# A change to a kernel

A Trainium2 kernel in raw Bass. Each change is traced through the code before it is run; then its result is given, and at the end why.

## The inputs

From the reference program:

~~~python
D_MODEL = 1024
BATCH = 1
SEQ = 256
DEPTH = 2
GRID_W = 64
CTX_LEN = 256
HEAD_DIM = 64
MIX_WIDTH = D_MODEL
FOURIER_GROUPS = 4
FOURIER_WIDTH = MIX_WIDTH // 4
FOURIER_GROUP_DIM = FOURIER_WIDTH // FOURIER_GROUPS
GQA_HEADS = (MIX_WIDTH // 2) // HEAD_DIM
GQA_KV_HEADS = GQA_HEADS // 4
NA_HEADS = (MIX_WIDTH // 4) // HEAD_DIM
NA_WIN_H = 8
NA_WIN_W = 16
Q_BLOCK = 128
ROPE_THETA = 10000.0
ROPE_PAIRS_PER_AXIS = HEAD_DIM // 4
D_FF = 256 * math.ceil(8 * D_MODEL / 3 / 256)
N_BRANCHES = 3
N_MOD = 9
EPS = 1e-6
GQA_Q_WIDTH = GQA_HEADS * HEAD_DIM
GQA_KV_WIDTH = GQA_KV_HEADS * HEAD_DIM
NA_WIDTH = NA_HEADS * HEAD_DIM
PROJ_SPLITS = tuple(int(v) for v in np.cumsum([FOURIER_WIDTH, GQA_Q_WIDTH, GQA_KV_WIDTH, GQA_KV_WIDTH, NA_WIDTH, NA_WIDTH, NA_WIDTH]))
IN_PROJ_WIDTH = PROJ_SPLITS[-1] + N_BRANCHES * D_MODEL
kernel_name = "hybrid_gated_mixer_dit_block"
_drawn_inputs = setup_inputs
def setup_inputs(seed: int = 0) -> dict:
    key = jax.random.key(seed)
    ks = jax.random.split(key, 24)
    f32 = jnp.float32
    L, D = DEPTH, D_MODEL
    def w(k, shape, fan_in, gain=1.0):
        return (gain * fan_in ** -0.5) * jax.random.normal(k, shape, f32)
    def g(k, shape):
        return 1.0 + 0.02 * jax.random.normal(k, shape, f32)
    return {
        "x": jax.random.normal(ks[0], (BATCH, SEQ, D), f32),
        "c": jax.random.normal(ks[1], (BATCH, D), f32),
        "ctx": jax.random.normal(ks[2], (BATCH, CTX_LEN, D), f32),
        "c_ctx": jax.random.normal(ks[3], (D,), f32),
        "mod_w": w(ks[4], (L, D, N_MOD * D), D, 0.5),
        "mod_b": 0.01 * jax.random.normal(ks[5], (L, N_MOD * D), f32),
        "norm_ffn1": g(ks[6], (L, D)),
        "ffn1_w_in": w(ks[7], (L, D, 2 * D_FF), D),
        "ffn1_w_out": w(ks[8], (L, D_FF, D), D_FF),
        "norm_mix": g(ks[9], (L, D)),
        "w_in": w(ks[10], (L, D, IN_PROJ_WIDTH), D),
        "q_norm": g(ks[11], (L, HEAD_DIM)),
        "k_norm": g(ks[12], (L, HEAD_DIM)),
        "na_rpb": 0.1 * jax.random.normal(ks[13], (L, NA_HEADS, 2 * NA_WIN_H - 1, 2 * NA_WIN_W - 1), f32),
        "w_fourier": w(ks[14], (L, FOURIER_WIDTH, D), FOURIER_WIDTH),
        "w_gqa_out": w(ks[15], (L, GQA_Q_WIDTH, D), GQA_Q_WIDTH),
        "w_na_out": w(ks[16], (L, NA_WIDTH, D), NA_WIDTH),
        "w_o": w(ks[17], (L, D, D), D),
        "norm_ffn2": g(ks[18], (L, D)),
        "ffn2_w_in": w(ks[19], (L, D, 2 * D_FF), D),
        "ffn2_w_out": w(ks[20], (L, D_FF, D), D_FF),
        "final_norm": g(ks[21], (D,)),
    }
def setup_inputs(seed=0):
    import zlib
    import numpy as np
    out = dict(_drawn_inputs(seed))
    spreads = {}
    factors = {'mod_b': 5.071,
     'norm_ffn1': 8.0,
     'norm_mix': 8.0,
     'q_norm': 8.0,
     'k_norm': 8.0,
     'na_rpb': 8.0,
     'norm_ffn2': 8.0,
     'final_norm': 2.756}
    for name, (base, spread) in spreads.items():
        noise = np.random.default_rng([zlib.crc32(name.encode()), seed]).standard_normal(out[name].shape)
        drawn = base * np.exp(spread * noise) if base else spread * noise
        out[name] = __import__('jax').numpy.asarray(drawn.astype(out[name].dtype))
    for name, factor in factors.items():
        out[name] = (out[name] * factor).astype(out[name].dtype)
    return out
~~~

## The kernel

This version passes the check below. Parts that the changes do not touch are left out, as marked.

~~~python
from contextlib import ExitStack
import numpy as np
import concourse.bass as bass
from concourse import mybir
F32 = mybir.dt.float32
F32R = mybir.dt.float32r
ALU = mybir.AluOpType
ACT = mybir.ActivationFunctionType
AX_X = mybir.AxisListType.X
P = 128
D = 1024
DC = D // P
SEQ = 256
CTX = 256
TOK = SEQ + CTX
TT = SEQ // P
DEPTH = 2
GRID_W = 64
ROWS = SEQ // GRID_W
HD = 64
KV_HEADS = 2
GQA_CHUNKS = 4
NA_HEADS = 4
WIN_H, WIN_W = 8, 16
D_FF = 2816
FH = D_FF // P // 2
FW = 256
FG = 64
N_MOD = 9
MODC = N_MOD * DC
# ... lines 31 to 33 left out
MG = 512
MK = 4
MGC = MG // P
N_START = 4
RING = 4
LO_SPLIT = 4
U_GAP = 16
V_MODB, V_N1, V_NM, V_N2, V_FIN, V_C, V_CC, V_QN, V_KN, V_ROWS = 0, 72, 80, 88, 96, 104, 112, 120, 121, 122
class Phase:
    def __init__(self, plan, steps, kd, w=None):
        self.nu, self.steps, self.kd = len(kd), steps, kd
        self.w = w or [1] * len(kd)
        self.g0 = plan["g"]
# ... lines 47 to 50 left out
    def at(self, j, c, i=0, per=0):
        q = self.nu * c + j
        slot = (self.g0 + q) % RING
        if self.steps == 1:
            same = [self.w[jj] for jj in range(j + 1) if (j - jj) % RING == 0]
            return slot, self.g0 + q, self.base[slot] + 16 * sum(same)
        turns = self.nu * per // RING
        return slot, self.g0 + q + self.nu * per * i, self.base[slot] + 16 * self.w[j] * (q // RING + 1 + turns * i)
def build(nc, t, out):
    ctx = ExitStack()
    sem = {}
    def S(name):
        if name not in sem:
            sem[name] = ctx.enter_context(nc.semaphore(name))
        return sem[name]
    def place(st, name, shape, dt=F32):
        return st.enter_context(nc.sbuf_tensor(name, shape, dt))
# ... lines 68 to 75 left out
    FFN_IN, FFN_OUT = [8, 8], [6, 5]
    phases = {}
# ... lines 78 to 86 left out
    order = list(phases)
# ... lines 88 to 91 left out
    def norm_tokens(k):
        return TOK if k < 5 else SEQ
    BG_PARTS = {(0, 1): {("in", 0): 5, ("out", 0): 4, ("in", 1): 5, ("out", 1): 2}, (0, 2): {("in", 0): 4, ("in", 1): 4},
# ... lines 95 to 101 stand in the diff
        first = N_START * MG + s * WIDE
        parts, at = [], 0
        while at < WIDE:
            l, col = divmod(first + at, N_COLS)
            n = min(WIDE - at, N_COLS - col)
            parts.append((at, l, col, n))
# ... lines 108 to 119 left out
    def between(l):
        nk0, nk1, nq0, nq1, nv0, nv1 = (("head", FILL0 + i) for i in range(6))
        g0, g1, g2 = (("gate", j) for j in range(3))
# ... lines 123 to 136 left out
    u_hi = sb("u_hi", [P, DC, TOK], F32R)
    u_lo = sb("u_lo", [P, DC, TOK], F32R)
# ... lines 139 to 145 left out
    tmp = sb("tmp", [P, 4, TOK])
    mod_part = sb("mod_part", [P, MG])
    ident = sb("ident", [P, P])
# ... lines 149 to 152 left out
    vec = sb("vec", [P, DEPTH, V_ROWS])
    sil = sb("sil", [P, DC, 32])
    modcol = sb("modcol", [P, DEPTH, 2, MODC])
    colA = sb("colA", [P, 6, 2, DC])
    colB = sb("colB", [P, 6, 2, DC])
    colG = sb("colG", [P, 6, 2, DC])
    eps_col = sb("eps_col", [P, 1])
    shift_sum = sb("shift_sum", [P, 2, 2])
# ... lines 161 to 167 left out
    with ExitStack() as st:
# ... lines 169 to 173 left out
        mod_w = place(st, "mod_w", [P, 2, WIDE])
# ... lines 175 to 182 left out
    with ExitStack() as st:
        tok_rows = place(st, "tok_rows", [P, 2 * TT, D])
        mod_first = place(st, "mod_first", [P, N_START, DC, MG])
# ... lines 186 to 188 left out
    with ExitStack() as st:
        cat_hi = place(st, "cat_hi", [P, DC, TOK], F32R)
        cat_lo = place(st, "cat_lo", [P, DC, TOK], F32R)
        with ExitStack() as st2:
# ... lines 193 to 195 left out
            bias = place(st2, "bias", [P, TT, NA_HEADS, SEQ])
# ... lines 197 to 214 left out
    def y_cols(d):
        return tmp[:].rearrange("p a (b n) -> p (a b) n", n=SEQ)[:, d, :].rearrange("p a n -> p (a n)")
    def head_sq(c, n):
# ... lines 218 to 226 stand in the diff
    const_loaded = S("const_loaded")
    def wait(eng, s, value):
# ... lines 229 to 238 stand in the diff
        elif n - lo == 1:
            body(lo)
    def bodies(eng, n, body, mods, peel=False):
# ... lines 242 to 246 left out
    def finished(ph, j, c, i=0, per=0):
        return ph.at(j, c, i, per)[1] + 1
    def ffn_step(l, f, half):
        return ((2 * l + f - 1) * 2 + half) * FH
    def out_step(l, f, half=0):
# ... lines 252 to 257 left out
    def phase_of(k):
        l, w = divmod(k, 3)
        return phases[((l, 1, "in", 0), (l, "head"), (l, 2, "in", 0))[w]]
    def bodies_of_mods(l, f, part, half):
        parts = BG_PARTS.get((l, f), {})
        if (part, half) not in parts:
# ... lines 264 to 272 left out
    def first_bank(k):
        l, w = divmod(k, 3)
        return 0 if w == 1 else 2 * (ffn_step(l, (1, 0, 2)[w], 0) % 2)
# ... lines 276 to 279 left out
    def first_operand(k, v, cols=slice(0, SEQ)):
        if v:
            return u_hi[:, :, SEQ:TOK], u_lo[:, :, SEQ:TOK]
        return tuple(a[:, :, cols] for a in first_x(k))
# ... lines 284 to 289 left out
    def u_lo_of(k):
        return lo_half(norm_tokens(k), u_hi, u_lo)
# ... lines 292 to 297 left out
    def _(sp):
        sp.dma_start(ident[:], t["c_ident"]).then_inc(ident_loaded, 16)
        sp.dma_start(vec_rows[:], t["vec_rows"]).then_inc(vec_loaded, 16)
        for s in range(2):
            rows = (t["x"], t["ctx"])[s]
# ... lines 303 to 314 stand in the diff
                load(phases[order[0]], [(0, P, 0, DC, t["ffn1_w_in"][0].rearrange("(k p) c -> p k c", p=P)[:, :, col:col + P])], j, c, 0, 2)
        load_first(0)
# ... lines 317 to 319 left out
        for G in range(2, N_START):
            load_first(G)
        for key in order:
            ph = phases[key]
            l = key[0]
            if len(key) == 4:
                _, f, part, half = key
                w = t[f"ffn{f}_w_in"][l] if part == "in" else t[f"ffn{f}_w_out"][l]
                w = w.rearrange("(k p) c -> p k c", p=P)
                if part == "in":
                    def body(i, steps=2):
                        for c in range(steps):
                            if ph.g0 == 0 and isinstance(i, int) and i == 0:
                                continue
# ... lines 334 to 340 stand in the diff
                        for c in range(2):
                            for j in range(2):
                                k0, n = half * FH + j * FFN_OUT[0], FFN_OUT[j]
                                load(ph, [(0, P, 0, n, w[:, k0:k0 + n, bass.ds(c * P + i * (2 * P), P)])], j, c, i, 2)
                    turns(sp, DC // 2, body)
            elif key[1] == "head":
                w = t["w_in"][l].rearrange("(k p) c -> p k c", p=P)
                for idx, (kind, col) in enumerate(HEAD):
                    if kind == "q":
                        srcs = [(0, P, 0, DC, w[:, :, COL_Q + HD * h:COL_Q + HD * h + HD]) for h in (col, col + GQA_CHUNKS)]
                        slot, g, _ = ph.at(idx, 0)
                        wait(sp, S("w_lo_ready"), (g - RING + 1) * 2)
                        for up in (0, 1):
                            sp.dma_start(w_raw[:, slot, :, HD * up:HD * up + HD], srcs[up][4]).then_inc(w_loaded[slot], 16)
                    else:
                        load(ph, [(0, P, 0, DC, w[:, :, col:col + P])], idx, 0)
            elif key[1] == "gate":
# ... lines 358 to 361 left out
                def body(i):
                    for j in range(3):
                        load(ph, [(0, P, 0, DC, w[:, :, bass.ds(COL_GATE + j * D + i * P, P)])], j, 0, i, 1)
                    cols = bass.ds(i * P, P)
                    load(ph, [(HD, P, 2, 6, wg[1][:, :, cols]), (0, HD, 2, 6, wg[0][:, :, cols]),
                              (0, P, 0, 2, wf[:, :, cols]), (0, P, 6, 8, wn[:, :, cols])], 3, 0, i, 1)
# ... lines 368 to 370 left out
                def body(i):
                    for c in range(2):
                        for j in range(2):
                            load(ph, [(0, P, 0, DC, w[:, :, bass.ds((2 * c + j) * P + i * (4 * P), P)])], j, c, i, 2)
                turns(sp, 2, body)
        for a in range(TT):
            sp.wait_ge(S("y_rows_act"), a + 1)
            sp.wait_ge(S("y_rows_dve"), a + 1)
            sp.dma_start(out[a * P:a * P + P, :], y_rows[:, a, :]).then_inc(S("stored"), 16)
        sp.wait_ge(S("stored"), 16 * TT)
    @block.gpsimd
    def _(pool):
        for dst, name in ((head_mean, "c_head_mean"), (rope_swap, "c_rope_swap"), (band, "c_band")):
            pool.dma_start(dst[:], t[name]).then_inc(const_loaded, 16)
        pool.memset(ones_mean[:], 1.0 / D).then_inc(S("ones_set"), 1)
# ... lines 386 to 396 stand in the diff
            ph = phases[key]
            l = key[0]
# ... lines 399 to 408 stand in the diff
            elif key[1] == "head":
                for idx in range(len(HEAD)):
                    lo(ph, idx, 0)
            elif key[1] == "gate":
                turns(pool, DC, lambda i: [lo(ph, j, 0, i, 1) for j in range(4)])
# ... lines 414 to 416 left out
    def _(act):
        def hi(ph, j, c, i=0, per=0):
            slot, g, loaded = ph.at(j, c, i, per)
            n = ph.kd[j]
            act.wait_ge(w_loaded[slot], loaded)
            wait(act, S("w_used"), g - RING + 1)
            act.activation(w_hi[:, slot, 0:n, :], w_raw[:, slot, 0:n, :], ACT.Copy).then_inc(S("w_hi_ready"), 1)
# ... lines 424 to 434 left out
        def first_scaled(k, m, i=0):
            act.wait_ge(S("x_done"), x_count(k) + m + 1 + i * 2)
            for v in range(norm_tokens(k) // SEQ):
                cols = slice(SEQ * v, SEQ * v + SEQ)
# ... lines 439 to 442 left out
        def root_of(k):
            n = norm_tokens(k) // P
            act.wait_ge(S("ms_ready"), k)
            act.activation(root[:, 0:n], bank[:, 4, 0:n], ACT.Sqrt, bias=eps_col[:, 0:1]).then_inc(S("root_ready"), 1)
        def norm(k, key=None):
            n = norm_tokens(k)
            if k:
                ph = phases[key]
                root_of(k)
                for q in (3,) if k % 3 == 2 else (2, 3):
                    hi(ph, q % ph.nu, q // ph.nu)
# ... lines 454 to 463 stand in the diff
                        if d < DC - 1:
                            act.wait_ge(S("first_used"), (DC - 1) * (k - 1) + d + 1)
# ... lines 466 to 473 stand in the diff
                act.wait_ge(S("rstd_spread"), k + 1)
                act.activation(rstd[:, 0:n], bank[:, 5, 0:n], ACT.Copy).then_inc(S("rstd_copied"), 1)
                for q in (4, 5) if n == TOK else (5,):
                    hi(ph, q % ph.nu, q // ph.nu)
        def load_mod(G):
            act.wait_ge(S("mod_mm"), 2 * G)
            s, b = wide_of(G)
            for par in range(2):
                for at, l, col, n in wide_parts(s):
                    w = t["mod_w"][l].rearrange("(k p) c -> p k c", p=P)
                    act.dma_start(mod_w[:, par, at:at + n], w[:, 2 * b + par, col:col + n]).then_inc(mod_loaded[par], 16)
        def copy_mod(G):
            act.wait_ge(S("mod_mm"), 2 * G + 2)
            wait(act, S("mod_turned"), G)
            act.activation(mod_part[:], bank[:, 6, :], ACT.Copy).then_inc(S("mod_copied"), 1)
        def ffn(l, f):
# ... lines 490 to 498 left out
            for half in (0, 1):
# ... lines 500 to 512 left out
                def first_silu():
                    act.wait_ge(S("gate_scaled"), 2 * l + f - 1)
                    for v in range(n // SEQ):
                        cols = slice(SEQ * v, SEQ * v + SEQ)
                        last = act.activation(sg[:, s0 % 2, cols], sg[:, s0 % 2, cols], ACT.Silu, bias=shift_sum[:, 1, v:v + 1])
                    last.then_inc(S("silu_ready"), 1)
                def body(i):
                    start = half == 0 and isinstance(i, int) and i == 0
                    for c in range(2):
                        if start and c == 0:
                            if not k:
                                for j in range(2):
                                    hi(ph, j, 2)
                        elif not start:
                            for j in range(2):
                                hi(ph, j, c + 1, i, 2)
                        if c == 1:
                            next_mod(mods, i)
                        if start and c == 0 and k:
                            first_silu()
                        else:
                            silu(c + i * 2, c, i)
# ... lines 535 to 541 left out
                def body(i, tail=False):
                    for c in range(2):
                        if not (tail and c == 1):
                            for j in range(2):
                                hi(ph, j, c + 1, i, 2)
                        if tail and c == 0 and following(key):
                            first_hi(following(key))
                        if c == 1:
                            next_mod(mods, i)
                        if half == 1:
                            square_at(m0 + c + i * 2, DC * (nxt - 1) + c + i * 2, c, c + i * 2, norm_tokens(nxt))
                            if nxt < 6:
                                first_scaled(nxt, c, i)
# ... lines 555 to 560 left out
        for a in range(2 * TT):
            act.wait_ge(rows_loaded[a // TT], 16)
            act.activation(u_lo[:, 2 * a:2 * a + 2, :].rearrange("p a n -> p (a n)"), tok_rows[:, a, :], ACT.Square,
                           accum_out=row_sq[:, a:a + 1]).then_inc(S("row_sq_done"), 1)
        act.wait_ge(S("ones_set"), 3)
        act.wait_ge(S("row_sq_done"), 2 * TT)
# ... lines 567 to 573 stand in the diff
            wait(act, S("o_ready"), job0[l] // 2)
            act.wait_ge(S("mod_mm"), 2 * BG_BASE[l, 1] + 2 * BG_COUNT[l, 1])
            act.dma_start(dft_chan[:], t["c_dft_chan"]).then_inc(S("dft_loaded"), 16)
            act.dma_start(dft_tok[:], t["c_dft_tok"]).then_inc(S("dft_loaded"), 16)
            norm(norm_of(l, 0), (l, "head"))
            ph = phases[l, "head"]
            act.wait_ge(S("u_ready"), DC * (norm_of(l, 0) + 1))
            act.dma_start(rope_cs, t["c_rope"]).then_inc(S("rope_loaded"), 16)
            act.dma_start(bias[:], t["na_bias"][l]).then_inc(S("bias_loaded"), 16)
# ... lines 583 to 626 left out
            def exps(q):
                kind, c, up, s = js[q]
                J = job0[l] + q
# ... lines 630 to 636 left out
            def copy_pt(q):
                J = job0[l] + q
# ... lines 639 to 678 left out
            def body(i, last=False):
                hi(ph, 2, 0, i, 1)
                gate(i, 0)
                hi(ph, 3, 0, i, 1)
                gate(i, 1)
                if not last:
                    hi(ph, 0, 1, i, 1)
                    gate(i, 2)
                    hi(ph, 1, 1, i, 1)
                else:
                    first_hi((l, "wo"))
                    gate(i, 2)
# ... lines 691 to 709 left out
        act.activation(root[:, 0:TT], bank[:, 4, 0:TT], ACT.Sqrt, bias=eps_col[:, 0:1]).then_inc(S("root_ready"), 1)
        act.wait_ge(S("row_rstd"), 1)
        for a in range(TT):
            act.wait_ge(S("yt_first"), a + 1)
            act.activation(y_rows[:, a, 0:512], bank[:, 2 * a, :], ACT.Copy, scale=rstd[:, a:a + 1]).then_inc(S("y_rows_act"), 1)
    @block.vector
    def _(dve):
        chain = [0]
        def link(ins):
# ... lines 719 to 741 stand in the diff
                o = 3 * DC * w + 2 * DC
                link(dve.tensor_tensor(colG[:, k, v, :], modcol[:, l, v, o:o + DC], vec[:, l, o:o + DC], ALU.add))
                if w != 1:
                    link(dve.tensor_scalar(colG[:, k, v, :], colG[:, k, v, :], 0.5, None, ALU.mult))
        def add_squares(Q, par, n):
            dve.wait_ge(S("sq_ready"), Q + 1)
            wait(dve, S("ssq_added"), Q)
            dve.tensor_tensor(ssq[:, 0:n], ssq[:, 0:n], sq[:, par, 0:n], ALU.add).then_inc(S("ssq_added"), 1)
        def first_split(k, m, i=0):
            dve.wait_ge(S("first_hi_done"), DC * (k - 1) + m + 1 + i * 2)
            for v in range(norm_tokens(k) // SEQ):
                xs = x[:, bass.ds(m + i * 2, 1), SEQ * v:SEQ * v + SEQ].rearrange("p a n -> p (a n)")
                hs, ls = (a[:, bass.ds(m + i * 2, 1)].rearrange("p a n -> p (a n)") for a in first_operand(k, v))
                last = dve.scalar_tensor_tensor(out=ls, in0=xs, scalar=colA[:, k, v, bass.ds(m + i * 2, 1)], in1=hs.bitcast(F32),
                                                op0=ALU.mult, op1=ALU.subtract)
            last.then_inc(S("first_u_ready"), 1)
        def rstd_of(k):
            n = norm_tokens(k)
            tiles = n // P
            dve.wait_ge(S("root_ready"), k + 1)
# ... lines 762 to 801 stand in the diff
            dve.tensor_reduce(modcol[:, layer, :, bass.ds(group * MGC, MGC)], parts, AX_X, ALU.add).then_inc(S("mod_kept"), 1)
        def wide_extract(mods, i):
            if not (mods and i in mods and wide_of(mods[i])[1] == DC // 2 - 1):
                return
            G = mods[i]
            dve.wait_ge(S("mod_mm"), 2 * G + 2)
            link(dve.transpose(mod_part[:], bank[:, 6, :]))
            rows = mod_part[:].rearrange("p (a r) -> p r a", r=32)[:, 0:2]
            parts = wide_parts(wide_of(G)[0])
# ... lines 811 to 814 left out
            last.then_inc(S("mod_kept"), 1)
# ... lines 816 to 825 left out
        def update(done, b, m, k, n):
            dve.wait_ge(S("w_used"), done)
            for v in range(n // SEQ):
                cols = slice(SEQ * v, SEQ * v + SEQ)
# ... lines 830 to 833 left out
        def ffn(l, f):
# ... lines 835 to 837 left out
            for half in (0, 1):
# ... lines 839 to 858 left out
                def first_hidden():
                    b = s0 % 2
                    dve.wait_ge(S("w_used"), finished(phases[l, f, "in", 0], 1, 0))
                    for u, (dst, done) in ((1, (sg, "gate_scaled")), (0, (hf, "up_scaled"))):
                        for v in range(n // SEQ):
                            cols = slice(SEQ * v, SEQ * v + SEQ)
# ... lines 865 to 868 left out
                    for v in range(n // SEQ):
                        cols = slice(SEQ * v, SEQ * v + SEQ)
# ... lines 871 to 874 left out
                def body(i):
                    start = half == 0 and isinstance(i, int) and i == 0
                    if start and k:
                        first_hidden()
                    else:
                        hidden(0 + i * 2, 0, i)
                    hidden(1 + i * 2, 1, i)
                    wide_extract(mods, i)
# ... lines 883 to 894 left out
                def body(i):
                    for c in range(2):
# ... lines 897 to 901 left out
                        if half == 1:
# ... lines 903 to 905 left out
                            else:
                                m = c + i * 2
                                dve.wait_ge(S("x_done"), m0 + m + 1)
                                dve.tensor_scalar(y_cols(bass.ds(m, 1)), x[:, bass.ds(m, 1), 0:SEQ].rearrange("p a n -> p (a n)"),
                                                  vec[:, 0, bass.ds(V_FIN + m, 1)], None, ALU.mult).then_inc(S("y_ready_t"), 1)
# ... lines 911 to 917 left out
        dve.tensor_copy(vec[:], vec_bank).then_inc(S("vec_ready"), 1)
        dve.wait_ge(S("vec_ready"), 1)
        link(dve.tensor_scalar(gq[:], vec[:, :, V_QN], HD ** -0.5, None, ALU.mult))
        for d in range(DC):
            if d == DC - 2:
# ... lines 923 to 935 stand in the diff
            norm(k)
            def raw(c):
                idx = QK[c]
                n = head_tokens(l, HEAD[idx][0])
                dve.wait_ge(S("w_used"), finished(phases[l, "head"], idx, 0))
                if c < 2:
                    for v in range(n // SEQ):
                        cols = slice(SEQ * v, SEQ * v + SEQ)
                        last = dve.tensor_tensor(qk[:, c, cols], first_half(k, idx, v), rstd[:, cols], ALU.mult)
                    link(last)
                    for v in range(n // SEQ):
                        cols = slice(SEQ * v, SEQ * v + SEQ)
# ... lines 948 to 964 left out
            def mask_bias(j):
                dve.wait_ge(S("bias_loaded"), 16 * (l + 1))
                part = bias[:, j // 2, 2 * (j % 2):2 * (j % 2) + 2, :].rearrange("p h (i k) -> p (h i) k", k=GRID_W)
# ... lines 968 to 980 left out
            per = 2 if l == DEPTH - 1 else 4
            def maximum(q):
                kind, c, up, s = js[q]
                J = job0[l] + q
# ... lines 985 to 1012 left out
            def normalise(q):
                kind, c, up, s = js[q]
                J = job0[l] + q
# ... lines 1016 to 1022 left out
            def copy_pt(q):
                kind, c, up, s = js[q]
                J = job0[l] + q
# ... lines 1026 to 1054 left out
            def body(i):
                dve.wait_ge(S("sig_ready"), 3 * MG0 + 3 + i * 3)
                dve.wait_ge(S("w_used"), finished(phases[key], 3, 0, i, 1))
                for j in range(3):
                    gates = first_sig(j, n) if isinstance(i, int) and i == 0 else sig[:, j, 0:n]
                    last = dve.tensor_tensor(tmp[:, j, 0:n], bank[:, 3 + j, 0:n], gates, ALU.mult)
                last.then_inc(S("prod_done"), 1)
                dve.wait_ge(S("prod_done"), MG0 + 1 + i)
                dve.tensor_tensor(tmp[:, 3, 0:n], tmp[:, 0, 0:n], tmp[:, 1, 0:n], ALU.add).then_inc(S("sum_step"), 1)
                dve.wait_ge(S("sum_step"), 2 * MG0 + 1 + i * 2)
                dve.tensor_tensor(tmp[:, 3, 0:n], tmp[:, 3, 0:n], tmp[:, 2, 0:n], ALU.add).then_inc(S("sum_step"), 1)
                dve.wait_ge(S("sum_step"), 2 * MG0 + 2 + i * 2)
                ms = mg_hi[:, bass.ds(i, 1), 0:n].rearrange("p a n -> p (a n)")
                dve.tensor_copy(ms, tmp[:, 3, 0:n]).then_inc(S("mg_hi_done"), 1)
                dve.wait_ge(S("mg_hi_done"), MG0 + 1 + i)
                dve.tensor_tensor(mg_lo[:, bass.ds(i, 1), 0:n].rearrange("p a n -> p (a n)"), tmp[:, 3, 0:n],
                                  ms.bitcast(F32), ALU.subtract).then_inc(S("mg_ready"), 1)
# ... lines 1072 to 1091 left out
    def _(pe):
        def products(ph, j, c, i, per, dst, hi_, lo_, k0, n, start, stop, k_wait=None, both_in=None):
            slot, g, _ = ph.at(j, c, i, per)
# ... lines 1095 to 1106 left out
        def three(dst, slot, kk, hi_, lo_, ka, n, start, stop):
            return three_of(dst, slot, kk, hi_[:, ka, 0:n], lo_[:, ka, 0:n], start, stop)
# ... lines 1109 to 1117 left out
        def pair(ph, units, dsts, n, k, first=True):
            early = first and k > 0
            slots, goals = [], []
            for (j, c) in units:
                slot, g, _ = ph.at(j, c)
# ... lines 1123 to 1126 left out
            for kk in range(DC):
# ... lines 1128 to 1133 left out
                for u, (s, d, nn) in enumerate(zip(slots, dsts, n)):
# ... lines 1135 to 1145 left out
                    if kk == DC - 1:
                        last.then_inc(S("w_used"), 1)
                if early:
                    if kk < DC - 1:
                        last.then_inc(S("first_used"), 1)
                    if kk == MEAN_AT[sum(n)]:
                        mean_square(k)
                    if kk == SPREAD_AT[sum(n)]:
# ... lines 1154 to 1183 stand in the diff
                last = pe.matmul(bank[:, 4, a:a + 1], ssq[:, P * a:P * a + P], ones_mean[:, 0:1], start=True, stop=True)
            last.then_inc(S("ms_ready"), 1)
        def spread(k):
            n = norm_tokens(k)
            pe.wait_ge(S("rstd_diag"), k + 1)
# ... lines 1189 to 1196 stand in the diff
                last.then_inc(S("mod_mm"), 1)
        def wide_rounds(G):
            s, b = wide_of(G)
            if b == 0:
                pe.wait_ge(S("mod_copied"), N_START)
                pe.wait_ge(S("mod_kept"), N_START + s)
            for par in range(2):
                pe.wait_ge(mod_loaded[par], wide_loads(G))
# ... lines 1205 to 1209 left out
        def mod_turn(G):
            pe.wait_ge(S("mod_copied"), G + 1)
            wait(pe, S("mod_kept"), G)
            for a in range(MGC):
                last = pe.transpose(bank[:, 7, P * a:P * a + P], mod_part[:, P * a:P * a + P], ident[:])
            last.then_inc(S("mod_turned"), 1)
# ... lines 1216 to 1235 left out
                def body(i):
                    if half == 0 and not k and isinstance(i, int) and i == 0:
                        start_pairs(n)
                        return
                    for c in range(2):
                        hidden(c + i * 2, c, i)
                        if c == 0 and mods and i in mods:
                            wide_rounds(mods[i])
# ... lines 1244 to 1248 left out
                def body(i):
                    for c in range(2):
                        pe.wait_ge(S("x_done"), m0 - 1 + c + i * 2)
                        for j in range(2):
                            def hidden_wait(kc):
                                if kc == 0:
                                    pe.wait_ge(S("h_ready"), s0 + FH - 2)
                                elif kc >= FH - 2:
                                    pe.wait_ge(S("h_ready"), s0 + kc + 1)
                            products(ph, j, c, i, 2, bank[:, 4 + c, 0:n], h_hi, lo_half(n, h_hi, h_lo), j * FFN_OUT[0], n,
                                     j == 0, j == 1, hidden_wait if c == 0 else None,
                                     4 + c if folded_unit(l, f, half, i, c) else None)
                        if c == 0 and mods and i in mods:
                            wide_rounds(mods[i])
# ... lines 1263 to 1271 left out
        def turn_x(d):
            wait(pe, S("x_done"), d - 2)
# ... lines 1274 to 1279 stand in the diff
        for d in range(DC - 2):
            turn_x(d)
        pe.wait_ge(S("sil_ready"), 1)
        mod_rounds(0)
        for d in range(DC - 2, DC):
            turn_x(d)
# ... lines 1286 to 1292 stand in the diff
            pe.wait_ge(S("mod_kept"), mods_done(l, 1))
            ph = phases[l, "head"]
            nh = len(HEAD)
            pe.wait_ge(const_loaded, 16 * 3)
            def statistics(c):
                n = head_tokens(l, HEAD[QK[c]][0])
                pe.wait_ge(S("qk_sq"), 5 * l + c + 1)
                wait(pe, S("qk_root"), 5 * l + c)
                pe.matmul(bank[:, 4, 0:n], head_mean[:], head_sq(c, n), start=True, stop=True).then_inc(S("qk_ms"), 1)
            def swap(c):
                pe.wait_ge(S("qk_normed"), 5 * l + c + 1)
                wait(pe, S("qk_ready"), 5 * l + c)
# ... lines 1305 to 1404 left out
            def transposes(q):
                kind, c, up, s = js[q]
                J = job0[l] + q
# ... lines 1408 to 1460 left out
            def body(i):
                for j in range(3):
                    if isinstance(i, int) and i == 0:
                        continue
                    wait(pe, S("sig_ready"), 3 * MG0 + j - 2 + i * 3)
                    products(ph, j, 0, i, 1, bank[:, j, 0:n], u_hi, u_lo, 0, n, True, True)
                wait(pe, S("prod_done"), MG0 + i)
                if isinstance(i, int):
                    pe.wait_ge(S("cat_ready"), DC * (l + 1))
                slot, g, _ = ph.at(3, 0, i, 1)
                pe.wait_ge(S("w_lo_ready"), g * 2 + 2)
                for b, (k0, k1) in enumerate(((0, 2), (2, 6), (6, 8))):
                    for kk in range(k0, k1):
                        last = three(bank[:, 3 + b, 0:n], slot, kk, cat_hi, cat_lo, kk, n, kk == k0, kk == k1 - 1)
                last.then_inc(S("w_used"), 1)
# ... lines 1476 to 1529 left out
    norm = 1.0 / np.sqrt(SEQ * FG)
    both = np.stack([np.cos(b) * norm, -np.sin(b) * norm])
# ... lines 1532 to 1555 left out
        rows = [a["mod_b"][l], a["norm_ffn1"][l], a["norm_mix"][l], a["norm_ffn2"][l], a["final_norm"], a["c"][0], a["c_ctx"],
                a["q_norm"][l], a["q_norm"][l], a["k_norm"][l], a["k_norm"][l]]
# ... lines 1558 to 1568 left out
~~~

## The check

Each version is built for the chip and then run in the instruction-level simulator with its race detector on. The run must end, and the outputs must be finite and agree with the reference within bounds. A version can fail by a data race, a semaphore race, a deadlock, NaN or inf, wrong values, a read of memory that it has not written, or a refusal by the build. The simulator fills memory that was never written with NaN and refuses most reads of bytes that still belong to an earlier tile. The race detector takes semaphore waits and drains, with what follows from them, as order. Queue order serves between TensorE's matmuls and transposes, except in the row-tile case below; on another engine it does not order a compute instruction's write after an earlier compute instruction's read, whatever the distance. It also counts as data races, when nothing orders them, two engines on one PSUM bank and 32-partition quadrant, reads included; two matmuls from different row tiles of one tiling mode into one bank and quadrant; and two Pool instructions in which different Q7 cores both read or both write the same 16 partitions, the cores being counted from each operand's start partition. A wait on an engine's compute instruction covers its earlier compute instructions. Most reads of SBUF or PSUM bytes last written under another tensor's name are refused, padding included.

## Change 1, to the kernel above

~~~diff
--- before.py
+++ after.py
@@ -95,7 +95,7 @@
                 (1, 1): {("in", 0): 4, ("in", 1): 4}}
     BG_COUNT = {k: sum(v.values()) for k, v in BG_PARTS.items()}
     BG_BASE = {k: N_START + sum(BG_COUNT[o] for o in BG_COUNT if o < k) for k in BG_COUNT}
-    START_GROUPS = (0, 2, 1, 3)
+    START_GROUPS = (2, 0, 3, 1)
     N_COLS = N_MOD * D
     WIDE = 4 * MG
     def wide_parts(s):
@@ -218,9 +218,12 @@
         return (sq[:, 0, 0:n], sq[:, 1, 0:n], tmp[:, 2, 0:n])[c % 3]
     bank = ctx.enter_context(nc.psum_tensor("bank", [P, 8, 512], F32))
     vec_bank = bank[:, 4, 0:DEPTH * V_ROWS].rearrange("p (l r) -> p l r", l=DEPTH)
+    START_BANKS = (2, 3, 7, 6)
+    def scaled_chunk(k, d):
+        return bank[:, START_BANKS[d], :] if k == 0 and d < DC // 2 else tmp[:, d % 3, :]
     w_loaded = [S(f"w_loaded{i}") for i in range(RING)]
     mod_loaded = [S(f"mod_loaded{i}") for i in range(2)]
-    first_loaded = [S(f"first_loaded{i}") for i in range(N_START)]
+    first_loaded = [S(f"first_loaded{i}") for i in range(2 * N_START)]
     rows_loaded = [S(f"rows_loaded{i}") for i in range(2)]
     vec_loaded = S("vec_loaded")
     ident_loaded = S("ident_loaded")
@@ -229,10 +232,9 @@
         if not (isinstance(value, int) and value <= 0):
             eng.wait_ge(s, value)
     def turns(eng, n, body, peel=False):
-        lo = 0
-        if peel:
-            body(0)
-            lo = 1
+        lo = int(peel)
+        for q in range(lo):
+            body(q)
         if n - lo > 1:
             with eng.Fori(lo, n) as i:
                 body(i)
@@ -303,12 +305,18 @@
             sp.dma_start(tok_rows[:, TT * s:TT * s + TT, :], rows.rearrange("(a p) d -> p a d", p=P)).then_inc(rows_loaded[s], 16)
         def load(ph, srcs, j, c, i=0, per=0):
             slot, g, _ = ph.at(j, c, i, per)
-            wait(sp, S("w_lo_ready"), (g - RING + 1) * 2)
+            if isinstance(g, int) and RING <= g < 2 * RING:
+                sp.wait_ge(S("w_lo_ready"), (g - RING) // 2 * 4 + 4)
+            else:
+                wait(sp, S("w_lo_ready"), (g - RING + 1) * 2)
             for p0, p1, k0, k1, src in srcs:
                 sp.dma_start(w_raw[p0:p1, slot, k0:k1, :], src).then_inc(w_loaded[slot], 16)
         def load_first(G):
             g = START_GROUPS[G]
-            sp.dma_start(mod_first[:, g], t["mod_w"][0].rearrange("(k p) c -> p k c", p=P)[:, :, MG * g:MG * g + MG]).then_inc(first_loaded[G], 16)
+            w = t["mod_w"][0].rearrange("(k p) c -> p k c", p=P)
+            for kh in range(2):
+                ks = slice(MK * kh, MK * kh + MK)
+                sp.dma_start(mod_first[:, g, ks], w[:, ks, MG * g:MG * g + MG]).then_inc(first_loaded[2 * G + kh], 16)
         def load_early(c):
             for j in range(2):
                 col = j * D_FF + c * P
@@ -334,7 +342,7 @@
                             for j in range(2):
                                 col = j * D_FF + (half * FH + c) * P + i * (2 * P)
                                 load(ph, [(0, P, 0, DC, w[:, :, bass.ds(col, P)])], j, c, i, 2)
-                    turns(sp, FH // 2, body, peel=ph.g0 == 0)
+                    turns(sp, FH // 2, body, peel=2 if ph.g0 == 0 else 0)
                     body(FH // 2, 1)
                 else:
                     def body(i):
@@ -386,11 +394,11 @@
         pool.memset(ones_f[:], 1.0).then_inc(S("ones_set"), 1)
         pool.memset(eps_col[:], EPS).then_inc(S("ones_set"), 1)
         pool.memset(sil[:], 0.0).then_inc(S("sil_cleared"), 1)
-        def lo(ph, j, c, i=0, per=0):
+        def lo(ph, j, c, i=0, per=0, parts=(0, 1)):
             slot, g, _ = ph.at(j, c, i, per)
             n = ph.kd[j]
             pool.wait_ge(S("w_hi_ready"), g + 1)
-            for k0, k1 in ((0, LO_SPLIT), (LO_SPLIT, n)):
+            for k0, k1 in [((0, LO_SPLIT), (LO_SPLIT, n))[q] for q in parts]:
                 pool.tensor_tensor(w_lo[:, slot, k0:k1, :], w_raw[:, slot, k0:k1, :], w_hi[:, slot, k0:k1, :].bitcast(F32),
                                    ALU.subtract).then_inc(S("w_lo_ready"), 1)
         for key in order:
@@ -399,10 +407,15 @@
             if len(key) == 4:
                 def body(i, steps=2):
                     for c in range(steps):
+                        if ph.g0 == 0 and isinstance(i, int) and i == 0:
+                            for part in range(2):
+                                for j in range(2):
+                                    lo(ph, j, c, parts=(part,))
+                            continue
                         for j in range(2):
                             lo(ph, j, c, i, 2)
                 if key[2] == "in":
-                    turns(pool, FH // 2, body)
+                    turns(pool, FH // 2, body, peel=ph.g0 == 0)
                     body(FH // 2, 1)
                 else:
                     turns(pool, DC // 2, body)
@@ -454,10 +467,11 @@
             for d in range(DC):
                 if k == 0 and d == DC // 2:
                     for G in range(2, N_START):
-                        hi(phases[order[0]], G - 2, 1)
                         copy_mod(G)
                     load_mod(BG_BASE[0, 1])
                 q = DC * k + d
+                if k == 0 and d % (DC // 2) == 0:
+                    act.wait_ge(S("start_shift"), 2 * d // DC + 1)
                 act.wait_ge(S("t_ready"), q + 1)
                 for v in range(n // SEQ):
                     if k and SEQ * v + SEQ == n:
@@ -466,8 +480,12 @@
                         else:
                             act.wait_ge(S("w_used"), finished(ph, 1 % ph.nu, 1 // ph.nu))
                     cols = slice(SEQ * v, SEQ * v + SEQ)
-                    last = act.activation(u_hi[:, d, cols], tmp[:, d % 3, cols], ACT.Identity, bias=colB[:, k, v, d:d + 1])
+                    last = act.activation(u_hi[:, d, cols], scaled_chunk(k, d)[:, cols], ACT.Identity, bias=colB[:, k, v, d:d + 1])
+                    if k == 0 and v == 0:
+                        last.then_inc(S("u_hi_stream"), 1)
                 last.then_inc(S("u_hi_done"), 1)
+                if k == 0 and d in (0, 2, 3):
+                    hi(phases[order[0]], d % 2 if d else 1, d // 2)
                 if k and n == SEQ and d == DC - 3:
                     hi(ph, 4 % ph.nu, 4 // ph.nu)
             if k:
@@ -567,7 +585,7 @@
         act.activation(root[:, 0:2 * TT], row_sq[:], ACT.Sqrt, bias=eps_col[:, 0:1], scale=1.0 / D).then_inc(S("root_ready"), 1)
         for G in range(2):
             copy_mod(G)
-            hi(phases[order[0]], G, 0)
+        hi(phases[order[0]], 0, 0)
         norm(0)
         for l in range(DEPTH):
             ffn(l, 1)
@@ -719,23 +737,29 @@
             chain[0] += 1
             ins.then_inc(S("dve_chain"), 1)
             dve.wait_ge(S("dve_chain"), chain[0])
-        def columns_norm(k, d0=0, d1=DC):
+        def columns_scale(k, d0=0, d1=DC):
             l, w = k // 3, k % 3
-            b0, b1 = 3 * DC * w + d0, 3 * DC * w + d1
-            a0, a1 = b0 + DC, b1 + DC
+            a0, a1 = 3 * DC * w + DC + d0, 3 * DC * w + DC + d1
             both = lambda cols: cols.unsqueeze(1).to_broadcast([P, 2, d1 - d0])
             rows = vec if k else vec_bank
             gain = rows[:, l, V_N1 + DC * w + d0:V_N1 + DC * w + d1]
-            dve.tensor_tensor(colB[:, k, :, d0:d1], modcol[:, l, :, b0:b1], both(rows[:, l, b0:b1]), ALU.add)
             link(dve.tensor_tensor(colA[:, k, :, d0:d1], modcol[:, l, :, a0:a1], both(rows[:, l, a0:a1]), ALU.add))
             link(dve.scalar_tensor_tensor(out=colA[:, k, :, d0:d1], in0=colA[:, k, :, d0:d1], scalar=1.0, in1=both(gain),
                                           op0=ALU.add, op1=ALU.mult))
-            if k:
-                shift = colB[:, k].rearrange("p v d -> p d v")
-                shift_hi, shift_lo = first_operand(k, 0, slice(SEQ, SEQ + 2))
-                link(dve.tensor_copy(shift_hi, shift))
-                dve.tensor_tensor(shift_lo, shift, shift_hi.bitcast(F32), ALU.subtract)\
-                   .then_inc(S("shift_ready"), 1)
+        def columns_shift(k, d0=0, d1=DC):
+            l, w = k // 3, k % 3
+            b0, b1 = 3 * DC * w + d0, 3 * DC * w + d1
+            rows = vec if k else vec_bank
+            return dve.tensor_tensor(colB[:, k, :, d0:d1], modcol[:, l, :, b0:b1],
+                                     rows[:, l, b0:b1].unsqueeze(1).to_broadcast([P, 2, d1 - d0]), ALU.add)
+        def columns_norm(k):
+            columns_shift(k)
+            columns_scale(k)
+            shift = colB[:, k].rearrange("p v d -> p d v")
+            shift_hi, shift_lo = first_operand(k, 0, slice(SEQ, SEQ + 2))
+            link(dve.tensor_copy(shift_hi, shift))
+            dve.tensor_tensor(shift_lo, shift, shift_hi.bitcast(F32), ALU.subtract)\
+               .then_inc(S("shift_ready"), 1)
         def columns_gate(k):
             l, w = k // 3, k % 3
             for v in range(2):
@@ -762,40 +786,72 @@
             link(dve.reciprocal(rstd_col[:, 0:tiles], root[:, 0:tiles]))
             dve.tensor_tensor(rstd[:, 0:n].rearrange("p (a t) -> p a t", t=P), ident[:].unsqueeze(1).to_broadcast([P, tiles, P]),
                               rstd_col[:, 0:tiles].unsqueeze(2).to_broadcast([P, tiles, P]), ALU.mult).then_inc(S("rstd_diag"), 1)
+        def scale(k, d, v):
+            cols = slice(SEQ * v, SEQ * v + SEQ)
+            return dve.scalar_tensor_tensor(out=scaled_chunk(k, d)[:, cols], in0=x[:, d, cols], scalar=colA[:, k, v, d:d + 1],
+                                            in1=bank[:, 5, cols], op0=ALU.mult, op1=ALU.mult)
+        def remainder(k, d, v):
+            cols = slice(SEQ * v, SEQ * v + SEQ)
+            return dve.scalar_tensor_tensor(out=u_lo_of(k)[:, d, cols], in0=scaled_chunk(k, d)[:, cols], scalar=colB[:, k, v, d:d + 1],
+                                            in1=u_hi[:, d, cols].bitcast(F32), op0=ALU.add, op1=ALU.subtract)
+        def start_norm():
+            def scaled(d, vs=(0, 1)):
+                if d >= DC // 2 + 1:
+                    dve.wait_ge(S("u_ready"), d - 2)
+                for v in vs:
+                    last = scale(0, d, v)
+                if vs[-1] == 1:
+                    last.then_inc(S("t_ready"), 1)
+            def left(d):
+                dve.wait_ge(S("u_hi_stream"), d + 1)
+                remainder(0, d, 0)
+                dve.wait_ge(S("u_hi_done"), d + 1)
+                remainder(0, d, 1).then_inc(S("u_ready"), 1)
+            half = DC // 2
+            dve.wait_ge(S("rstd_spread"), 1)
+            start_scale(0)
+            scaled(0)
+            scaled(1)
+            start_shift(0)
+            scaled(2, (0,))
+            left(0)
+            scaled(2, (1,))
+            scaled(3, (0,))
+            left(1)
+            scaled(3, (1,))
+            left(2)
+            left(3)
+            start_scale(1)
+            scaled(half)
+            start_shift(1)
+            for d in range(half, DC):
+                if d + 1 < DC:
+                    scaled(d + 1)
+                left(d)
         def norm(k):
             n = norm_tokens(k)
-            if k:
-                rstd_of(k)
+            rstd_of(k)
             dve.wait_ge(S("rstd_spread"), k + 1)
-            def scale(d):
+            def scaled(d):
                 if d >= 3:
                     dve.wait_ge(S("u_ready"), DC * k + d - 2)
                 for v in range(n // SEQ):
-                    cols = slice(SEQ * v, SEQ * v + SEQ)
-                    last = dve.scalar_tensor_tensor(out=tmp[:, d % 3, cols], in0=x[:, d, cols], scalar=colA[:, k, v, d:d + 1],
-                                                    in1=bank[:, 5, cols], op0=ALU.mult, op1=ALU.mult)
+                    last = scale(k, d, v)
                 last.then_inc(S("t_ready"), 1)
-            scale(0)
+            scaled(0)
             for d in range(DC):
                 q = DC * k + d
-                halfway = k == 0 and d == DC // 2 - 1
-                if d + 1 < DC and not halfway:
-                    scale(d + 1)
+                if d + 1 < DC:
+                    scaled(d + 1)
                 dve.wait_ge(S("u_hi_done"), q + 1)
                 for v in range(n // SEQ):
-                    cols = slice(SEQ * v, SEQ * v + SEQ)
-                    last = dve.scalar_tensor_tensor(out=u_lo_of(k)[:, d, cols], in0=tmp[:, d % 3, cols], scalar=colB[:, k, v, d:d + 1],
-                                                    in1=u_hi[:, d, cols].bitcast(F32), op0=ALU.add, op1=ALU.subtract)
+                    last = remainder(k, d, v)
                 last.then_inc(S("u_ready"), 1)
-                if halfway:
-                    start_columns(1)
-                    scale(d + 1)
-            if k:
-                dve.wait_ge(S("rstd_copied"), k)
-                ph = phase_of(k)
-                dve.wait_ge(S("w_used"), finished(ph, 1 % ph.nu, 1 // ph.nu))
-                b = first_bank(k)
-                link(dve.tensor_copy(shift_sum[:], bank[:, b:b + 2, SEQ:SEQ + 2]))
+            dve.wait_ge(S("rstd_copied"), k)
+            ph = phase_of(k)
+            dve.wait_ge(S("w_used"), finished(ph, 1 % ph.nu, 1 // ph.nu))
+            b = first_bank(k)
+            link(dve.tensor_copy(shift_sum[:], bank[:, b:b + 2, SEQ:SEQ + 2]))
         def mod_extract(G, layer, group):
             dve.wait_ge(S("mod_turned"), G + 1)
             parts = bank[:, 7, :].rearrange("p (a j r) -> p r a j", a=MGC, j=4)[:, 0:2]
@@ -923,13 +979,15 @@
                 rstd_of(0)
             dve.wait_ge(S("x_turned"), d + 1)
             dve.tensor_copy(x[:, d, :], bank[:, d % 3, :]).then_inc(S("x_done"), 1)
-        def start_columns(h):
-            for G in range(2 * h, 2 * h + 2):
-                mod_extract(G, 0, START_GROUPS[G])
+        def start_scale(h):
+            mod_extract(2 * h, 0, START_GROUPS[2 * h])
+            dve.wait_ge(S("mod_kept"), 2 * h + 1)
+            columns_scale(0, DC // 2 * h, DC // 2 * h + DC // 2)
+        def start_shift(h):
+            mod_extract(2 * h + 1, 0, START_GROUPS[2 * h + 1])
             dve.wait_ge(S("mod_kept"), 2 * h + 2)
-            columns_norm(0, DC // 2 * h, DC // 2 * h + DC // 2)
-        start_columns(0)
-        norm(0)
+            columns_shift(0, DC // 2 * h, DC // 2 * h + DC // 2).then_inc(S("start_shift"), 1)
+        start_norm()
         for l in range(DEPTH):
             ffn(l, 1)
             k = norm_of(l, 0)
@@ -1154,30 +1212,31 @@
                         spread(k)
         def start_pairs(n):
             ph = phases[order[0]]
-            def half_pair(c, kk0, between=()):
-                slots = []
+            def part(c, j, kk):
+                slot, g, _ = ph.at(j, c)
+                pe.wait_ge(S("w_lo_ready"), 4 * c + j + (3 if kk >= LO_SPLIT else 1))
+                pe.wait_ge(S("u_ready"), kk + 1)
+                last = three(bank[:, 2 * c + j, 0:n], slot, kk, u_hi, u_lo, kk, n, kk == 0, kk == DC - 1)
+                if kk == DC - 1:
+                    last.then_inc(S("w_used"), 1)
+            for j, kk in ((0, 0), (0, 1), (1, 0), (1, 1), (0, 2), (1, 2), (0, 3), (1, 3)):
+                part(0, j, kk)
+            mod_rounds(2)
+            for kk in range(DC // 2):
+                if kk == 2:
+                    mod_turn(2)
+                    mod_rounds(3)
+                if kk == 3:
+                    mod_turn(3)
                 for j in range(2):
-                    slot, g, _ = ph.at(j, c)
-                    pe.wait_ge(S("w_lo_ready"), g * 2 + (2 if kk0 else 1))
-                    slots.append(slot)
-                for kk in range(kk0, kk0 + DC // 2):
-                    pe.wait_ge(S("u_ready"), kk + 1)
-                    for j, s in enumerate(slots):
-                        last = three(bank[:, 2 * c + j, 0:n], s, kk, u_hi, u_lo, kk, n, kk == 0, kk == DC - 1)
-                        if kk == DC - 1:
-                            last.then_inc(S("w_used"), 1)
-                    for step in between[kk - kk0:kk - kk0 + 1]:
-                        step()
-            def second_round():
-                mod_rounds(2)
-            def third_round():
-                mod_turn(2)
-                mod_rounds(3)
-            half_pair(0, 0, (lambda: None, second_round, third_round, lambda: mod_turn(3)))
-            half_pair(1, 0)
-            half_pair(0, DC // 2)
+                    part(1, j, kk)
+            for kk in range(DC // 2, DC):
+                for j in range(2):
+                    part(0, j, kk)
             wide_rounds(BG_BASE[0, 1])
-            half_pair(1, DC // 2)
+            for kk in range(DC // 2, DC):
+                for j in range(2):
+                    part(1, j, kk)
         def mean_square(k):
             pe.wait_ge(S("ssq_added"), DC * k)
             for a in range(norm_tokens(k) // P):
@@ -1189,8 +1248,8 @@
             pe.matmul(bank[:, 5, 0:n], ones_f[:], rstd[:, 0:n], start=True, stop=True).then_inc(S("rstd_spread"), 1)
         def mod_rounds(G):
             wait(pe, S("mod_copied"), G)
-            pe.wait_ge(first_loaded[G], 16)
             for kh in range(2):
+                pe.wait_ge(first_loaded[2 * G + kh], 16)
                 w = mod_first[:, START_GROUPS[G], MK * kh:MK * kh + MK, :]
                 for j in range(MK):
                     last = pe.matmul(bank[32 * j:32 * j + 32, 6, :], sil[:, MK * kh + j, :], w[:, j, :], start=kh == 0, stop=kh == 1)
@@ -1274,6 +1333,10 @@
             for a in range(2 * TT):
                 last = pe.transpose(bank[:, d % 3, P * a:P * a + P], tok_rows[:, a, P * d:P * d + P], ident[:])
             last.then_inc(S("x_turned"), 1)
+        def warm(count):
+            pe.wait_ge(S("x_done"), DC)
+            for _ in range(count):
+                pe.matmul(bank[:, 0, 0:SEQ], ident[:], tok_rows[:, 0, 0:SEQ], start=True, stop=True)
         pe.wait_ge(S("vec_ready"), 1)
         pe.wait_ge(S("ones_set"), 3)
         pe.wait_ge(S("ones_r_set"), 1)
@@ -1286,7 +1349,9 @@
         spread(0)
         mod_turn(0)
         mod_rounds(1)
+        warm(1)
         mod_turn(1)
+        warm(3)
         for l in range(DEPTH):
             ffn(l, 1)
             k = norm_of(l, 0)
~~~

### Trace

1. Hunks in order.
- `START_GROUPS` becomes (2, 0, 3, 1): scale groups come before shift groups.
- `START_BANKS = (2, 3, 7, 6)`: `scaled_chunk(0, d)` for d<4 moves from `tmp` to PSUM banks 2, 3, 7, 6. `first_loaded` grows to 8 semaphores.
- `turns`: `peel` becomes a count.
- SP `load`: new `w_lo_ready` thresholds for g=4..7. `load_first` is split into two DMAs. The first phase peels 2.
- Pool `lo`: the first four units are issued part-major.
- ACT `norm(0)`: `hi` calls move, new `start_shift` wait, new `u_hi_stream` increment.
- DVE: `columns_norm` is split, `start_norm` is new, `start_scale` and `start_shift` replace `start_columns`.
- PE: `start_pairs` is reordered, `mod_rounds` waits per half, `warm` writes bank 0.

2. `modcol` groups. MGC=4, so group g fills columns 4g..4g+3. The scale for k=0 reads columns 8+d0.. and the shift reads d0... For h=0, scale needs group 2 = START_GROUPS[0] and shift needs group 0 = START_GROUPS[1]. For h=1 they are groups 3 and 1. All four match. `mod_kept >= 2h+1` and `2h+2` follow each extract.

3. `w_lo_ready` counts. The Pool order for c=0 is (j0,p0)=1, (j1,p0)=2, (j0,p1)=3, (j1,p1)=4, and 5..8 for c=1. PE waits `4c+j+1` for kk<4 and `4c+j+3` otherwise, which matches. SP waits `(g-4)//2*4+4`: 4 for g=4,5 and 8 for g=6,7, enough for slots 0,1 and 2,3. With peel=2, g is an int for i=1. ACT issues `hi` g0 before the norm, then d=0 gives (1,0)=g1, d=2 gives (0,1)=g2, d=3 gives (1,1)=g3. The `w_hi_ready` order stays 1..4.

4. PSUM writes by DVE are fp32 with one PSUM tensor input (`bank[:, 5]`). `remainder` has in0 in PSUM and in1 `u_hi` in SBUF. The Trainium skill, PSUM page, allows VectorE at most one PSUM tensor input and 4-byte writes, so both are legal.

5. DVE and ACT on one chunk bank. ACT waits `t_ready >= d+1`, which follows both v writes. `left(d)` waits `u_hi_stream >= d+1`, raised by the v=0 activation, and then `remainder(0, d, 0)` reads `bank[:, START_BANKS[d], 0:256]`. ACT issues its v=1 activation right after, reading `bank[:, START_BANKS[d], 256:512]`. Is that ACT read ordered against the DVE read? The only DVE wait covering it is `dve.wait_ge(S("u_hi_done"), d + 1)`, which stands after `remainder(0, d, 0)`. ACT has no wait between v=0 and v=1 for k=0, because the inner waits stand under `if k and ...`. So for d=0 DVE reads bank 2 columns 0..255 while ACT reads bank 2 columns 256..511, all 128 partitions. The Trainium skill, PSUM page, states that a ScalarE read with a VectorE read on one bank and quadrant collides even at disjoint columns, and the check counts it as a race.

6. Could something earlier on DVE cover ACT's v=1 read of d=0? Before `left(0)` DVE runs `start_scale(0)`, `scaled(0)`, `scaled(1)`, `start_shift(0)`, `scaled(2,(0,))`. In these calls the ACT-sourced waits reach it only through PE: `mod_turned >= 2` follows `mod_copied >= 2`, issued before `norm(0)`. ACT's v=1 activation comes after `start_shift >= 1`, so no earlier wait can cover it. In the other direction, ACT waits on nothing from DVE between `t_ready >= 1` and v=1. The pair is unordered on every schedule, and it repeats for d=1 (bank 3), d=2 (bank 7) and d=3 (bank 6). For d>=4 the chunk is `tmp` in SBUF, where two reads of disjoint columns are harmless.

7. Earlier owners of the four banks.
- Bank 2: `turn_x` writes banks d%3, last at d=5, and DVE copies it out. `scaled(0)` writes bank 2 after that DVE read. DVE waits in between on `mod_kept >= 1` and its `dve_chain` links, which cover its earlier instructions. Closed.
- Bank 7: `scaled(2,(0,))` follows `mod_extract(1)` and the wait `mod_kept >= 2`. PE's `mod_turn(1)` is covered by `mod_turned >= 2`.
- Bank 6: `scaled(3,(0,))` follows ACT's `copy_mod(1)` through `mod_copied` 2, `mod_turned` 2. Closed.
- Bank 3 has no earlier use before `scaled(1)`.

8. Later PE reuse. `mod_rounds(2)` writes bank 6 after `part(0, j, 3)`, which waits `u_ready >= 4`. That follows `left(3)`, which waited `u_hi_done >= 4`. The same wait covers banks 2 and 3 for `part(1, j, kk)` and bank 7 for `mod_turn(2)`. These reuses are ordered.

9. `warm` writes bank 0 after `x_done >= 8`, which covers the DVE copies from bank 0. `part(0,0,0)` then starts bank 0 with start=True in PE queue order. `tok_rows` and `ident` were read by PE earlier under waits.

10. Deadlock check. PE `part(1,0)` for c=0 needs `w_lo_ready` 2, hence `hi` g1 after ACT d=0, whose own waits are on DVE. ACT at d=4 waits `mod_mm` 6 for `copy_mod(2)`. PE reaches `mod_rounds(2)` after `u_ready` 4, available by then. `part(1, j, 0..1)` needs counts 5 and 6, from g2 and g3, issued before d=4. `mod_rounds(3)` needs `mod_copied` 3, `copy_mod(3)` needs `mod_turned` 3. `mod_turn(3)` needs `mod_kept` 3 from `start_scale(1)`. No cycle appears.

11. `tmp` rotation for d>=4: d=4,5,6,7 use rows 1,2,0,1. `scaled(7)` waits `u_ready >= 5`, after `left(4)` and `u_hi_done` 5, so row 1 is free. In `columns_norm` for k>0, the `colB` write is covered by the following links before its copy.

12. Weighing. Counts, banks' handovers and the wait graph close. The fault of steps 5 and 6 holds on every schedule and is first met at `left(0)`: DVE's `remainder(0, 0, 0)` and ACT's v=1 activation on bank 2 with no wait between them. The forecast is a PSUM bank conflict reported as a data race.

Verdict before the run: it fails with a data race (chance of passing: 5 in 100).

### Result

The version failed with a data race.

~~~text
PsumBankConflict: PSUM bank conflict (core 0): DVE READ(bank) and the earlier Activation READ(bank) both use PSUM bank 2, partitions 0-31, and nothing orders them: the earlier instruction is Activation instruction #11 and engine DVE is only synchronized with Activation instructions through #10.
Prior Instruction I-1966 : ACT Activation out=[dt.float32r@u_hi_set+256:[[4096, 128], [1, 256]]] in=[dt.float32@bank_set+1280:[[4096, 128], [1, 256]], dt.float32@colB_set+8:[[96, 128], [1, 1]], 1, 0] func=ActivationFunctionType.Identity  update:S[u_hi_done]++1
Current Instruction I-4578 : DVE TensorScalarPtr wait:S[u_hi_stream]>=1 out=[dt.float32r@u_lo_set:[[4096, 128], [1, 256]]] in=[dt.float32@bank_set+1024:[[4096, 128], [1, 256]], dt.float32@colB_set:[[96, 128], [1, 1]], dt.float32@u_hi_set:[[4096, 128], [1, 256]]] op0=AluOpType.add reverse0=False op1=AluOpType.subtract reverse1=False apply_transpose=False is_tensor_scalar_addr=False is_scalar_tensor_tensor=True is_tensor_tensor_scan=False negate_second_output=False 
~~~

## Trying a fix

Steps 5 and 6 found it: DVE I-4578, `remainder(0, 0, 0)`, waits only `u_hi_stream` 1, while Activation #11, I-1966, reads bank 2's other half. For the four PSUM chunks, the first remainder needs `u_hi_done`; `tmp` chunks can keep `u_hi_stream`.

~~~diff
--- before.py
+++ after.py
@@ -804,5 +804,5 @@
                     last.then_inc(S("t_ready"), 1)
             def left(d):
-                dve.wait_ge(S("u_hi_stream"), d + 1)
+                dve.wait_ge(S("u_hi_done" if d < half else "u_hi_stream"), d + 1)
                 remainder(0, d, 0)
                 dve.wait_ge(S("u_hi_done"), d + 1)
~~~

`u_hi_done` at `d + 1` is raised by the v=1 activation, so both ACT reads of banks 2, 3, 7 and 6 precede DVE's reads. That activation needs only `t_ready` and `start_shift`, both raised before `left(d)`, so no cycle arises. No count changes, and the SBUF chunks still stream. A second fault in left-out lines or in the reordered PE start could still show, but the printed handovers close. Chance of passing: 88 in 100.

The patched version passed the check.

The run confirms that the wait on `u_hi_done` closes the race on all four PSUM chunks; the patched version was not run on a chip. The patch cures the fault. It gives up, for d<4, the overlap of DVE's first remainder with ACT's v=1 activation; chunks d=4 to 7 keep the early start behind `u_hi_stream`. The change's other hunks passed only together; none was tested alone. The try's "needs only" is too narrow: in queue order ACT also passes the `hi` calls before the norm and after d=0 and d=2, which wait on `w_loaded`. By the printed `load`, the loads of those units, g=0 to 2, wait on no `w_lo_ready`, so no cycle arises there either.

## Why change 1 failed

The deciding rule is the check's: two engines on one PSUM bank and 32-partition quadrant race unless ordered, reads included. The Trainium skill, PSUM page, agrees, for disjoint columns too. Before the change both halves lay in `tmp` in SBUF, and DVE waited `u_hi_done` before either read. By that page, overlapping reads on a chip raise `PSUM_COLLISION`, status 1004, and mostly return wrong data (not run).

The trace in hindsight. Steps 5 and 6 decided it, and the first run bore them out. The repeat for d=1, 2, 3 (banks 3, 7, 6) was not reached by that run; the patched version removes it with the same line, which covers every d<4. Step 7 found no earlier use of bank 3; the patched version keeps d=1 in bank 3. Step 2's column arithmetic follows the printed `group * MGC`, `a0` and `b0`, and the patched version keeps the same groups.

To carry over. When a change moves a staging buffer from SBUF into PSUM, or lets a consumer of a PSUM buffer start early, list every TensorE, ScalarE and VectorE access per bank and quadrant, reads and disjoint columns included. Check that semaphore waits or drains, with what follows from them, order each cross-engine pair. Halves that two engines are meant to use at the same time need different banks or quadrants.
